# A change to a kernel

A Trainium2 kernel in raw Bass. Each change is traced through the code before it is run; then its result is given, and at the end why.

## The inputs

From the reference program:

~~~python
D_MODEL = 1024
BATCH = 1
SEQ = 128
DEPTH = 2
DEC_BATCH = 1
DEC_SEQ = 128
PAST_LEN = 128
GRID_W = 64
D_CONV = 512
N_HEADS = 8
HEAD_DIM = 64
V_DIM = 2 * HEAD_DIM
ATTN_W = N_HEADS * V_DIM
AXIS_DIM = HEAD_DIM // 2
ROPE_BASE = 10000.0
Q_BLOCK = 128
D_FF = 2816
N_EXPERTS = 8
TOP_K = 2
D_FF_EXPERT = 1408
N_DENSE = (DEPTH + 1) // 2
N_MOE = DEPTH // 2
ALPHA = (2 * DEPTH) ** 0.25
BETA = (8 * DEPTH) ** -0.25
LN_EPS = 1e-5
D_IN = 3 * D_CONV + 3 * ATTN_W + 2 * D_MODEL
IN_SPLITS = [D_CONV, 2 * D_CONV, 3 * D_CONV, 3 * D_CONV + ATTN_W, 3 * D_CONV + 2 * ATTN_W,
             3 * D_CONV + 3 * ATTN_W, 3 * D_CONV + 3 * ATTN_W + D_MODEL]
kernel_name = 'hybrid_diffusion_conv_diffattn_step'
_drawn_inputs = setup_inputs
def setup_inputs(seed: int = 0) -> dict:
    key = jax.random.key(seed)
    ks = iter(jax.random.split(key, 40))
    def nrm(shape, scale):
        return jax.random.normal(next(ks), shape, jnp.float32) * scale
    d = D_MODEL
    return {
        'x_prompt': nrm((BATCH, SEQ, d), 1.0),
        'x_sample': nrm((DEC_BATCH, DEC_SEQ, d), 1.0),
        'cache_k': nrm((DEC_BATCH, DEPTH, N_HEADS, PAST_LEN, V_DIM), 1.0),
        'cache_v': nrm((DEC_BATCH, DEPTH, N_HEADS, PAST_LEN, V_DIM), 1.0),
        'c': nrm((DEC_BATCH, d), 1.0),
        'c_ctx': nrm((d,), 1.0),
        'ln_in_g': 1.0 + nrm((d,), 0.02),
        'ln_in_b': nrm((d,), 0.02),
        'ada_w': nrm((DEPTH, d, 6 * d), 0.5 * d ** -0.5),
        'ada_b': nrm((DEPTH, 6 * d), 0.02),
        'w_in': nrm((DEPTH, d, D_IN), d ** -0.5),
        'conv_w': nrm((DEPTH, 3, D_CONV), 0.5),
        'conv_b': nrm((DEPTH, D_CONV), 0.02),
        'w_conv_out': nrm((DEPTH, D_CONV, d), D_CONV ** -0.5),
        'lam_q1': nrm((DEPTH, HEAD_DIM), 0.1),
        'lam_k1': nrm((DEPTH, HEAD_DIM), 0.1),
        'lam_q2': nrm((DEPTH, HEAD_DIM), 0.1),
        'lam_k2': nrm((DEPTH, HEAD_DIM), 0.1),
        'subln_g': 1.0 + nrm((DEPTH, V_DIM), 0.02),
        'w_attn_out': nrm((DEPTH, ATTN_W, d), ATTN_W ** -0.5),
        'w_out': nrm((DEPTH, d, d), BETA * d ** -0.5),
        'ln1_g': 1.0 + nrm((DEPTH, d), 0.02),
        'ln1_b': nrm((DEPTH, d), 0.02),
        'ln2_g': 1.0 + nrm((DEPTH, d), 0.02),
        'ln2_b': nrm((DEPTH, d), 0.02),
        'ffn_w_gate': nrm((N_DENSE, d, D_FF), d ** -0.5),
        'ffn_w_up': nrm((N_DENSE, d, D_FF), d ** -0.5),
        'ffn_w_down': nrm((N_DENSE, D_FF, d), BETA * D_FF ** -0.5),
        'moe_router': nrm((N_MOE, d, N_EXPERTS), d ** -0.5),
        'moe_w_gate': nrm((N_MOE, N_EXPERTS, d, D_FF_EXPERT), d ** -0.5),
        'moe_w_up': nrm((N_MOE, N_EXPERTS, d, D_FF_EXPERT), d ** -0.5),
        'moe_w_down': nrm((N_MOE, N_EXPERTS, D_FF_EXPERT, d), BETA * D_FF_EXPERT ** -0.5),
    }
def setup_inputs(seed=0):
    import zlib
    import numpy as np
    out = dict(_drawn_inputs(seed))
    spreads = {}
    factors = {'ln_in_b': 2.677,
     'conv_b': 31.312,
     'lam_q1': 7.013,
     'lam_k1': 8.0,
     'lam_q2': 6.765,
     'lam_k2': 8.0,
     'subln_g': 39.687,
     'ln_in_g': 2.774}
    for name, (base, spread) in spreads.items():
        noise = np.random.default_rng([zlib.crc32(name.encode()), seed]).standard_normal(out[name].shape)
        drawn = base * np.exp(spread * noise) if base else spread * noise
        out[name] = __import__('jax').numpy.asarray(drawn.astype(out[name].dtype))
    for name, factor in factors.items():
        out[name] = (out[name] * factor).astype(out[name].dtype)
    return out
~~~

## The kernel

This version passes the check below. Parts that the changes do not touch are left out, as marked.

~~~python
import math
from contextlib import ExitStack
import concourse.bass as bass
from concourse import mybir
F32 = mybir.dt.float32
F32R = mybir.dt.float32r
ALU = mybir.AluOpType
ACT = mybir.ActivationFunctionType
AX_X = mybir.AxisListType.X
P = 128
D = 1024
KD = D // P
T = 128
G = 2
DEPTH = 2
# ... lines 16 to 24 left out
COL = 512
D_IN = 6656
IN_BLOCKS = D_IN // COL
ADA_BLOCKS = 6 * D // COL
QUAD = 4
# ... lines 30 to 34 left out
LATE = 22
OUT_QUAD = 3
WIDE = (COL, COL, FF - 2 * COL)
ALPHA = (2 * DEPTH) ** 0.25
# ... lines 39 to 46 left out
JOBS = HEADS * G
IDLE = 8
PASSES = NE + 3
B_GB, B_GC, B_U, B_Q, B_K, B_V, B_GCONV, B_GATTN = 0, 1, 2, 3, 5, 7, 9, 11
# ... lines 51 to 54 left out
def program(nc, a, out):
    with ExitStack() as ctx:
# ... lines 57 to 72 left out
        ident = sb("ident", [P, P])
# ... lines 74 to 84 left out
        mv = sb("mv", [P, G, 2])
        sd = sb("sd", [P, G + 1])
        rstd = sb("rstd", [P, G])
# ... lines 88 to 96 left out
        end_st = sb("end_st", [P, 2])
# ... lines 98 to 104 left out
        before = sb("before", [P, P])
# ... lines 106 to 116 left out
        bank = [ctx.enter_context(nc.psum_tensor(f"bank{i}", [P, COL], F32)) for i in range(8)]
# ... lines 118 to 123 left out
        gate_bc = [[flat[:, b * 1024:(b + 1) * 1024] for b in bs] for bs in ((B_K, B_K + 1), (B_U, B_GATTN + 1))]
# ... lines 125 to 131 left out
        best_y = [flat[:, b * 1024:(b + 2) * 1024].rearrange("p (g d) -> p g d", g=G) for b in (B_Q, B_V)]
# ... lines 133 to 138 left out
        ln_gb = [flat[:, b * 1024:(b + 2) * 1024].rearrange("p (w d) -> p w d", w=2) for b in (B_GCONV, 0, 0, 0, 0)]
# ... lines 140 to 176 left out
        ld_c, ld_cache, ld_ln = sem("ld_c"), sem("ld_cache"), sem("ld_ln")
        stored, kv_kept = sem("stored"), sem("kv_kept")
        ident_ok, const_ok = sem("ident_ok"), sem("const_ok")
        pool_s, dve_s, act_s = sem("pool_s"), sem("dve_s"), sem("act_s")
# ... lines 181 to 183 left out
        stats_ok, std_ok, nmr_ok, xhat_ok, x_ok = (sem(n) for n in ("stats_ok", "std_ok", "nmr_ok", "xhat_ok", "x_ok"))
# ... lines 185 to 209 left out
        back_sel, back_t, back_ok, rows_summed, back_mm = (
            sem(n) for n in ("back_sel", "back_t", "back_ok", "rows_summed", "back_mm"))
        slot_mm, slot_ok = sem("slot_mm"), sem("slot_ok")
        end_x, end_mean = sem("end_x"), sem("end_mean")
        scaled_ok, rstd_ok, diag_ok, fin_mm, fin_ok = (sem(n) for n in ("scaled_ok", "rstd_ok", "diag_ok", "fin_mm", "fin_ok"))
# ... lines 215 to 273 left out
        late_halves = range(2 * LATE, 2 * DEPTH * ADA_BLOCKS)
# ... lines 275 to 327 left out
        def _(sp):
            def free(i):
                if i >= 2 * SLOTS:
                    kind, n, half = stream[i - 2 * SLOTS]
                    if kind == "ada":
                        sp.wait_ge(ada_sum, 2 * n + half + 1)
                    elif kind == "weights":
                        sp.wait_ge(lo_done, split_count(n, half))
            def fill(r, half, src, k, n):
                dst = raw[:, r, 2 * half * UNIT:2 * half * UNIT + k * n].rearrange("p (k n) -> p k n", n=n)
                sp.dma_start(dst, src).then_inc(raw_in[r][half], 16)
# ... lines 339 to 366 left out
            def expert(q, w, others, others_at=SLOTS):
                for j in range(PER_EXPERT):
                    if j == others_at:
                        others()
                    for half in range(2):
                        s = j % SLOTS
                        sp.wait_ge(lo_done, (q + (j // SLOTS - 1)) * (PARTS * SLOTS) + (PARTS * s + 2 * half + 2))
                        fill(s, half, *pass_part(j, half, *w))
            def x_load(p):
                sp.dma_start(x_slot, x_rows[bass.ds(p * P, P), :]).then_inc(x_in, 16)
            def y_store(p, done):
                sp.wait_ge(y_ok, p * 2 + 2)
                sp.dma_start(y_rows[bass.ds(p * P, P), :], y_slot).then_inc(done, 16)
            def fill_first(n):
                for half in range(2):
# ... lines 382 to 385 left out
                    sp.dma_start(tile.rearrange("p (k n) -> p k n", k=KD),
                                 a["ada_w"][0][:, c0:c0 + COL // 2].rearrange("(k p) n -> p k n", p=P)).then_inc(landed, 16)
            def fill_unit(pos, unit):
# ... lines 389 to 394 left out
                sp.dma_start(raw[:, r, c0:c0 + UNIT].rearrange("p (k n) -> p k n", n=COL), src.rearrange("(k p) n -> p k n", p=P))\
                    .then_inc(raw_in[r][part] if unit % 2 else unit_in[pos][unit // 2], 16)
            for g, name in enumerate(("x_prompt", "x_sample")):
                sp.dma_start(x[:, g, :], a[name][0]).then_inc(ld_x[g], 16)
# ... lines 399 to 402 left out
            for i, (kind, n, half) in enumerate(stream):
                if i < N_FIRST:
                    continue
                free(i)
                r, part, _ = seat(i)
                if kind == "none":
                    sp.sem_inc(raw_in[r][part], 16)
                    continue
# ... lines 411 to 415 left out
            def first_rows():
                sp.wait_ge(x_sent, 16 * 2 * G)
                sp.wait_ge(gx_t, 1)
                x_load(1)
            def one(p, e):
                def between():
                    y_store(p - 1, y_sent)
                    sp.wait_ge(gx_t, p + 1)
                    x_load(p + 1)
                expert(p * Q_EXPERT + q, of(e), between)
            expert(q, of(0), first_rows, 2 * SLOTS)
            sp.wait_ge(plan_ok, 1)
            last_pass = sp.value_load(plan[0:1, 0:1], min_val=NE - 1, max_val=PASSES - 1)
            with sp.Fori(1, last_pass) as p:
                one(p, sp.value_load(plan[0:1, bass.ds(p, 1)], min_val=0, max_val=NE - 1))
# ... lines 431 to 439 stand in the diff
        def _(pool):
            n_self = [0]
            def then(ins):
                n_self[0] += 1
                ins.then_inc(pool_s, 1)
                pool.wait_ge(pool_s, n_self[0])
            def vec(row, src, n):
                pool.dma_start(vec_rows[row:row + n, :], src.rearrange("(n p) -> n p", p=P)).then_inc(ld_vec, 16)
            then(pool.memset(ident[:, :], 0.0))
            then(pool.affine_select(out=ident[:, :], in_=ident[:, :], compare_op=ALU.not_equal, fill=1.0, base=0,
                                    pattern=[[-1, P]], channel_multiplier=1))
            pool.sem_inc(ident_ok, 1)
            then(pool.memset(eps_c[:, :], EPS))
            pool.sem_inc(const_ok, 1)
            pool.wait_ge(rows_clear, 1)
            for l in range(DEPTH):
# ... lines 456 to 469 left out
            then(pool.affine_select(out=before[:, :], in_=all_ones[:, :], compare_op=ALU.is_gt, fill=0.0, base=0,
                                    pattern=[[1, P]], channel_multiplier=-1))
            then(pool.memset(pad[:, :, :], 0.0))
            pool.sem_inc(const_ok, 1)
            def load_ln(n):
                g, b = [(a["ln_in_g"], a["ln_in_b"]), (a["ln1_g"][0], a["ln1_b"][0]), (a["ln2_g"][0], a["ln2_b"][0]),
                        (a["ln1_g"][1], a["ln1_b"][1]), (a["ln2_g"][1], a["ln2_b"][1])][n]
                pool.dma_start(ln_gb[n][:, 0, :], g.unsqueeze(0).to_broadcast([P, D])).then_inc(ld_ln, 16)
                pool.dma_start(ln_gb[n][:, 1, :], b.unsqueeze(0).to_broadcast([P, D])).then_inc(ld_ln, 16)
# ... lines 479 to 483 left out
            def make_x(n):
                pool.wait_ge(ld_ln, 32 * (n + 1))
                for g in range(G):
                    pool.wait_ge(xhat_ok, 2 * (G * n + g + 1))
                    then(pool.tensor_tensor(x[:, g, :], xhat_at[n][:, g, :], ln_gb[n][:, 0, :], ALU.mult))
                    then(pool.tensor_tensor(x[:, g, :], x[:, g, :], ln_gb[n][:, 1, :], ALU.add))
                pool.sem_inc(x_ok, 1)
            for l in range(DEPTH):
                if l:
                    pool.wait_ge(j_sq, JOBS * l)
                for i, name in enumerate(("lam_q1", "lam_k1", "lam_q2", "lam_k2")):
# ... lines 495 to 511 left out
                for n in range(2 * l, 2 * l + gates):
                    if n % 2:
                        pool.wait_ge(merged, 2 * l + 2)
                    for g in range(G):
                        pool.dma_start(gate_bc[n % 2][g], gate_rows[n, g:g + 1, :].to_broadcast([P, D])).then_inc(gate_in[n % 2], 16)
# ... lines 517 to 534 left out
            pool.wait_ge(m_t, 4 * DEPTH)
# ... lines 536 to 543 left out
            pool.wait_ge(gate_row, DEPTH + 1)
            pool.dma_start(gate_rows[3].rearrange("g (k d) -> k g d", d=P),
                           ada_rows[0:KD, 0, G * P:2 * G * P].rearrange("k (g d) -> k g d", d=P)).then_inc(gate_kept, 16)
            pool.wait_ge(gate_kept, 16 * (DEPTH + 1))
            for g in range(G):
                pool.dma_start(gate_bc[1][g], gate_rows[3, g:g + 1, :].to_broadcast([P, D])).then_inc(gate_in[1], 16)
            pool.wait_ge(ld_ln, 32 * 2 * DEPTH)
# ... lines 551 to 555 left out
            pool.sem_inc(x_ok, 1)
# ... lines 557 to 564 left out
        def _(act):
            act_n = [0]
            def then(ins):
                act_n[0] += 1
                ins.then_inc(act_s, 1)
                act.wait_ge(act_s, act_n[0])
            def hi(q, s, units=range(PARTS), kind=FULL):
                for unit in units:
                    at, n = cut(kind, unit)
# ... lines 574 to 578 left out
                    nc.scalar.activation(w_hi[:, unit, 0:n], raw[:, r, at:at + n], ACT.Copy).then_inc(hi_done, 1)
            def ln_std(n, g):
                act.wait_ge(stats_ok, G * n + g + 1)
                nc.scalar.activation(sd[:, g:g + 1], mv[:, g, 1:2], ACT.Sqrt, bias=eps_c[:, 0:1]).then_inc(std_ok, 1)
            def ln_scale(n, g):
# ... lines 584 to 586 left out
                for half in range(2):
                    at = slice(half * COL, (half + 1) * COL)
# ... lines 589 to 596 left out
            def modulated_hi(n, g, half):
# ... lines 598 to 600 left out
                at = slice(4 * half, 4 * half + 4)
                nc.scalar.activation(xT_hi[:, at, g, :], modulated[:, g, at, :], ACT.Copy).then_inc(mod_hi, 1)
# ... lines 603 to 624 left out
            def ada_copy(i):
# ... lines 626 to 628 left out
                nc.scalar.activation(ada_rows[:, ROWS_AT[i], :], bank[ADA][:, :], ACT.Copy).then_inc(ada_out, 1)
            def gates_in_rows(l):
                act.wait_ge(gate_t, l + 1)
                at = slice(0, (2 - l) * G * P)
                nc.scalar.activation(ada_rows[0:KD, 0, at], bank[0][0:KD, at], ACT.Copy).then_inc(gate_row, 1)
# ... lines 634 to 656 left out
            def gathered(p):
                for i in range(2):
                    act.wait_ge(gx_t, p + 1)
                    nc.scalar.activation(xT_hi[:, 4 * i:4 * i + 4, 0, :], four(bank[i]), ACT.Copy).then_inc(gx_hi, 1)
            def one_pass(q, p, last, first=False):
                for j in range(PER_EXPERT):
                    nq, ns, n = q + (j + 1) // SLOTS, (j + 1) % SLOTS, (PASS_KINDS + [FULL])[j + 1]
                    ahead = j < PER_EXPERT - 1 or not last
                    if j in (5, 6, 7):
# ... lines 666 to 668 left out
                        nc.scalar.activation(hT_hi[:, k0:k1, 0, :], bank[4 + c % 2][:, 0:(k1 - k0) * T].rearrange("p (k t) -> p k t", t=T),
                                             ACT.Copy).then_inc(hT_hi_ok, 1)
                    if ahead:
                        hi(nq, ns, (0, 1), n)
                    if j == 4 and first:
                        act.wait_ge(gate_t, DEPTH + 1)
                        nc.scalar.activation(ada_rows[0:KD, 0, G * P:2 * G * P], bank[5][0:KD, 0:G * P], ACT.Copy).then_inc(gate_row, 1)
# ... lines 676 to 681 left out
                    if j == 8:
# ... lines 683 to 687 left out
                        nc.scalar.activation(y_slot[:, 0:COL], bank[6][:, :], ACT.Copy).then_inc(y_ok, 1)
# ... lines 689 to 695 left out
                    if j == 8:
                        multiplied(act, q + j // SLOTS, j % SLOTS)
                        nc.scalar.activation(y_slot[:, COL:2 * COL], bank[7][:, :], ACT.Copy).then_inc(y_ok, 1)
                    if j == 4 and last:
                        act.sem_inc(rows_go, 1)
# ... lines 701 to 707 left out
            act.dma_start(bias_rows[0:DEPTH * 6 * KD, :], a["ada_b"].rearrange("l (n p) -> (l n) p", p=P)).then_inc(ld_first, 16)
# ... lines 709 to 719 left out
            at = G * (QUAD - 1)
            nc.scalar.activation(cond_st[:, :, at:at + G], cond[:, :, :].rearrange("p g k -> p k g"), ACT.Copy).then_inc(silu_ok, 1)
            def first_unit_hi(n):
# ... lines 723 to 730 left out
                nc.scalar.activation(w_hi[:, n % PARTS, :], raw[:, r, c0:c0 + UNIT], ACT.Copy).then_inc(hi_done, 1)
            def first_modulated(i):
# ... lines 733 to 739 left out
                for g, done in enumerate((first_act, first_dve)):
                    act.wait_ge(done, i + 1)
                    nc.scalar.activation(xT_hi[:, ks, g, :], modulated[:, g, ks, :], ACT.Copy).then_inc(first_hi, 1)
# ... lines 743 to 749 left out
            for l in range(DEPTH):
                q0 = turn0[l]
                def evacuated(pos, as_is=False):
# ... lines 753 to 757 left out
                    if b < B_GCONV:
                        if b == B_GB:
                            act.wait_ge(x_ok, 2 * l + 1)
                        nc.scalar.activation(blk(b, 0), banks[0][:, :], ACT.Copy).then_inc(in_out0, 1)
                    elif as_is:
                        for g, kept in enumerate((in_out0, in_out1)):
                            nc.scalar.activation(blk(b, g), banks[g][:, :], ACT.Copy).then_inc(kept, 1)
# ... lines 765 to 767 left out
                def conv_part(c):
                    act.wait_ge(conv_f, KC * l + c + 1)
                    nc.scalar.activation(hT_hi[:, c, :, :], conv_res(c), ACT.Copy).then_inc(conv_hi, 1)
                def qk_kept(j):
# ... lines 772 to 775 left out
                    nc.scalar.activation(qkT[:, j % 2, 0:n], bank[QK][:, 0:n], ACT.Copy).then_inc(j_qkT, 1)
# ... lines 777 to 791 left out
                def heads_std(half):
                    act.wait_ge(j_sq, JOBS * l + JOBS // 2 * (half + 1))
                    at = slice(JOBS // 2 * half, JOBS // 2 * (half + 1))
                    nc.scalar.activation(osd[:, at], osq[:, at], ACT.Sqrt, bias=eps_c[:, 0:1], scale=1.0 / VD).then_inc(osd_ok, 1)
                def heads_turned(some):
                    for i in some:
                        act.wait_ge(oT_t, 4 * l + i + 1)
                        k0 = 4 - 4 * (i // 2)
                        nc.scalar.activation(hT_hi[:, k0:k0 + 4, i % 2, :], four(bank[i % 2]), ACT.Copy,
                                             scale=sublng[:, l:l + 1]).then_inc(oT_hi, 1)
# ... lines 802 to 806 left out
                for tick in ticks(l):
# ... lines 808 to 824 left out
                    if tick == STEP0[l] + 2 * JOBS and l == 0:
                        for g, kept in enumerate((in_out0, in_out1)):
# ... lines 827 to 847 left out
                else:
                    act.wait_ge(slot_mm, 1)
                    nc.scalar.activation(slot_no, bank[2][:, P:2 * P], ACT.Copy).then_inc(slot_ok, 1)
# ... lines 851 to 853 left out
                if l == 0:
                    for e in range(DENSE_PARTS):
                        expert(q0 + e * Q_EXPERT, e, e + 1 == DENSE_PARTS)
                    nc.scalar.activation(sd[:, G:G + 1], eps_c[:, 0:1], ACT.Sqrt)
                    to_next(2, turn0[1])
                else:
                    for i, b in enumerate((6, 7, 4, 5)):
                        act.wait_ge(xt_t, i + 1)
                        nc.scalar.activation(tokens[:, i // 2, i % 2 * COL:(i % 2 + 1) * COL], bank[b][:, :], ACT.Copy)\
# ... lines 863 to 867 left out
                    act.sem_inc(y_sent, 16)
                    for i, picked in enumerate((sel_half, gx_t)):
                        act.wait_ge(picked, 1)
                        nc.scalar.activation(xT_hi[:, 4 * i:4 * i + 4, 0, :], four(bank[i]), ACT.Copy).then_inc(gx_hi, 1)
# ... lines 872 to 877 left out
                    nc.scalar.activation(sd[:, G:G + 1], eps_c[:, 0:1], ACT.Sqrt)
                    act.wait_ge(end_x, 1)
                    nc.scalar.activation(best_y[1][:, 0, :], x[:, 0, :], ACT.Copy, scale=-1.0 / D,
                                         accum_out=end_st[:, 0:1]).then_inc(end_mean, 1)
                    act.wait_ge(end_mean, 1)
# ... lines 883 to 895 stand in the diff
            V = nc.vector
            def then(ins):
                dve_n[0] += 1
                ins.then_inc(dve_s, 1)
                dve.wait_ge(dve_s, dve_n[0])
            def lo(q, s, units=range(PARTS), kind=FULL):
                for unit in units:
                    at, n = cut(kind, unit)
                    r, half, _ = ring(q, s, unit // 2)
                    dve.wait_ge(hi_done, q * (PARTS * SLOTS) + (PARTS * s + unit + 1))
                    at += half * 2 * UNIT
                    V.tensor_tensor(w_lo[:, unit, 0:n], raw[:, r, at:at + n], w_hi[:, unit, 0:n].bitcast(F32),
                                    ALU.subtract).then_inc(lo_done, 1)
            def statistics(g):
                for half in range(2):
                    ins = V.bn_stats(st[:, g, half, :], x[:, g, half * COL:(half + 1) * COL])
                then(ins)
                V.bn_aggr(mv[:, g, :], st[:, g, :, :].rearrange("p a b -> p (a b)")).then_inc(stats_ok, 1)
            def scales(n, g):
                dve.wait_ge(std_ok, G * n + g + 1)
                then(V.reciprocal(rstd[:, g:g + 1], sd[:, g:g + 1]))
                V.scalar_tensor_tensor(out=nmr[:, g:g + 1], in0=mv[:, g, 0:1], scalar=-1.0, in1=rstd[:, g:g + 1],
# ... lines 918 to 924 left out
            def modulated_rests(n, g, half):
                dve.wait_ge(mod_hi, 2 * (G * (n - 1) + g) + half + 1)
                at = slice(4 * half, 4 * half + 4)
                V.tensor_tensor(xT_lo[:, at, g, :], modulated[:, g, at, :], xT_hi[:, at, g, :].bitcast(F32), ALU.subtract)\
                    .then_inc(mod_ok, 1)
            def residual_norm(n, q):
                dve.wait_ge(gate_in[n % 2], 16 * G * (n // 2 + 1))
                dve.wait_ge(x_ok, n + 1)
                def gated(g, half):
                    bc = gate_bc[n % 2][g][:, half * COL:(half + 1) * COL]
                    then(V.tensor_tensor(bc, bank[4 + 2 * g + half][:, :], bc, ALU.mult))
                def added(g, half):
                    at = slice(half * COL, (half + 1) * COL)
                    then(V.scalar_tensor_tensor(out=x[:, g, at], in0=x[:, g, at], scalar=ALPHA, in1=gate_bc[n % 2][g][:, at],
                                                op0=ALU.mult, op1=ALU.add))
                def half_statistics(g, half):
                    then(V.bn_stats(st[:, g, half, :], x[:, g, half * COL:(half + 1) * COL]))
                    if half:
                        V.bn_aggr(mv[:, g, :], st[:, g, :, :].rearrange("p a b -> p (a b)")).then_inc(stats_ok, 1)
                for half in range(2):
                    dve.wait_ge(group_out, 2 * n + half + 1)
                    gated(0, half)
                    added(0, half)
                    half_statistics(0, half)
                scales(n + 1, 0)
                if n < 2 * DEPTH - 2:
# ... lines 951 to 1006 left out
            def route():
# ... lines 1008 to 1023 left out
                dve.sem_inc(mask_ok, 1)
                then(V.tensor_tensor(rs[:, 2, :], rs[:, 1, :], rs[:, 0, :], ALU.subtract))
                dve.sem_inc(r_max, 1)
# ... lines 1027 to 1062 left out
            def passes():
# ... lines 1064 to 1066 left out
                for i in range(PASSES - NE):
                    then(V.scalar_tensor_tensor(out=chosen, in0=rank, scalar=float(i), in1=wide[:, 0, NE:2 * NE], op0=ALU.is_equal, op1=ALU.mult))
                    then(V.tensor_tensor_reduce(out=junk, in0=chosen, in1=iota[:, :], scale=1.0, scalar=float(NE), op0=ALU.mult,
                                                op1=ALU.add, accum_out=plan_f[:, NE + i:NE + i + 1]))
                then(V.tensor_copy(plan[:, :], plan_f[:, :]))
                dve.sem_inc(plan_ok, 1)
# ... lines 1073 to 1078 left out
            def gathered(p, halves=range(2)):
                for i in halves:
                    dve.wait_ge(gx_hi, p * 2 + (i + 1))
                    V.tensor_tensor(xT_lo[:, 4 * i:4 * i + 4, 0, :], four(bank[i]),
                                    xT_hi[:, 4 * i:4 * i + 4, 0, :].bitcast(F32), ALU.subtract).then_inc(gx_ok, 1)
# ... lines 1084 to 1091 left out
            def one_pass(q, p, last, between={}):
                for j in range(PER_EXPERT):
                    nq, ns, n = q + (j + 1) // SLOTS, (j + 1) % SLOTS, (PASS_KINDS + [FULL])[j + 1]
                    ahead = j < PER_EXPERT - 1 or not last
                    if j in (5, 6, 7):
# ... lines 1097 to 1099 left out
                        V.tensor_tensor(hT_lo[:, k0:k1, 0, :], bank[4 + c % 2][:, 0:(k1 - k0) * T].rearrange("p (k t) -> p k t", t=T),
                                        hT_hi[:, k0:k1, 0, :].bitcast(F32), ALU.subtract).then_inc(hT_ok, 1)
# ... lines 1102 to 1117 left out
            def expert_residual_norm(n):
                dve.wait_ge(gate_in[n % 2], 16 * G * (n // 2 + 1))
                dve.wait_ge(x_ok, n + 1)
                for g in range(G):
                    dve.wait_ge(y_in[1][g], 16)
# ... lines 1123 to 1156 stand in the diff
                t4 = [rope_t[:, i * 256:(i + 1) * 256].rearrange("p (m c i) -> p m c i", c=2, i=16) for i in range(4)]
                cos = rope[:, 0, :].rearrange("p (c i) -> p c i", c=2).unsqueeze(1).to_broadcast([P, 8, 2, 16])
                sin = rope[:, 1, :].rearrange("p (c i) -> p c i", c=2).unsqueeze(1).to_broadcast([P, 8, 2, 16])
                return x1, x2, t4, cos, sin
            def rotate_products(b):
# ... lines 1162 to 1166 left out
            def rotate_sums(b):
                x1, x2, t4, _, _ = rotated(b)
                V.tensor_tensor(x1, t4[0], t4[1], ALU.subtract)
# ... lines 1170 to 1175 left out
            def ada_keep(i, cols):
# ... lines 1177 to 1182 left out
                dve.sem_inc(ada_kept, 1)
# ... lines 1184 to 1187 left out
            def first_keep(i):
# ... lines 1189 to 1192 left out
                dve.sem_inc(ada_kept, 1)
            def first_coefficients(i):
                ks = slice(2 * i, 2 * i + 2)
# ... lines 1196 to 1200 left out
                dve.sem_inc(first_coef, 1)
            def first_unit_lo(n):
# ... lines 1203 to 1206 left out
                V.tensor_tensor(w_lo[:, n % PARTS, :], raw[:, r, c0:c0 + UNIT], w_hi[:, n % PARTS, :].bitcast(F32),
                                ALU.subtract).then_inc(lo_done, 1)
# ... lines 1209 to 1225 left out
            V.bn_aggr(mv[:, 1, :], st[:, 1, :, :].rearrange("p a b -> p (a b)")).then_inc(stats_ok, 1)
# ... lines 1227 to 1229 left out
            for half in range(2):
                at = slice(half * COL, (half + 1) * COL)
                V.tensor_scalar(xhat_at[0][:, 1, at], x[:, 1, at], rstd[:, 1:2], nmr[:, 1:2], ALU.mult, ALU.add).then_inc(xhat_ok, 1)
# ... lines 1233 to 1239 left out
            def x_step(n, step):
                g, w = divmod(step, 2)
                if step == 0:
                    dve.wait_ge(ld_ln, 32 * (n + 1))
                    dve.wait_ge(xhat_ok, 2 * G * (n + 1))
                then(V.tensor_tensor(x[:, g, :], x[:, g, :] if w else xhat_at[n][:, g, :], ln_gb[n][:, w, :], ALU.add if w else ALU.mult))
            for i in range(FIRST):
                for n in ((), (3,), (6,), (9,))[i]:
                    first_unit_lo(n)
                if i == 2:
                    dve.wait_ge(vec_t, 2)
                    then(V.tensor_copy(vecT[:, :], bank[2][:, P:2 * P]))
                    dve.sem_inc(vec_ok, 1)
# ... lines 1253 to 1266 left out
            def coefficients(n):
# ... lines 1268 to 1274 left out
                dve.sem_inc(coef_ok, 1)
            for l in range(DEPTH):
                q0 = turn0[l]
                def evacuated(pos):
# ... lines 1279 to 1283 left out
                    if b == B_GB:
                        dve.wait_ge(x_ok, 2 * l + 1)
# ... lines 1286 to 1307 left out
                def heads_scaled(half):
                    at = slice(JOBS // 2 * half, JOBS // 2 * (half + 1))
# ... lines 1310 to 1312 left out
                    V.tensor_tensor(o, o, ors[:, at].unsqueeze(2).to_broadcast([P, 8, VD]), ALU.mult).then_inc(on_ok, 1)
                def heads_rests(some):
                    for i in some:
                        dve.wait_ge(oT_hi, 4 * l + i + 1)
                        k0 = 4 - 4 * (i // 2)
                        at = (slice(None), slice(k0, k0 + 4), i % 2, slice(None))
                        V.scalar_tensor_tensor(out=hT_lo[at], in0=four(bank[i % 2]), scalar=sublng[:, l:l + 1],
                                               in1=hT_hi[at].bitcast(F32), op0=ALU.mult, op1=ALU.subtract).then_inc(oT_ok, 1)
# ... lines 1321 to 1342 left out
                for tick in ticks(l):
                    pos, unit = divmod(tick - 1, PARTS)
                    if tick == (FIRST_TICK if l == 0 else 3):
                        dve.wait_ge(ld_lam, 64 * (l + 1))
                        for i in range(2):
                            ins = V.tensor_tensor_reduce(out=lamv[:, 2 * i, :], in0=lamv[:, 2 * i, :], in1=lamv[:, 2 * i + 1, :],
                                                         scale=1.0, scalar=0.0, op0=ALU.mult, op1=ALU.add,
# ... lines 1350 to 1375 left out
                    if tick - (1 if l == 0 and tick < 18 else 2) in turned_by:
                        rotate_sums(ORDER_IN[turned_by[tick - (1 if l == 0 and tick < 18 else 2)]])
                        dve.sem_inc(roped, 1)
                    if tick in X_AT[l]:
                        x_step(2 * l, X_AT[l][tick])
                        if X_AT[l][tick] == 2 * G - 1:
                            dve.sem_inc(x_ok, 1)
                    if tick == GCU_AT:
# ... lines 1384 to 1386 left out
                        dve.sem_inc(gcu_ok, 1)
# ... lines 1388 to 1411 left out
                def merged_rests(some):
                    for i in some:
                        dve.wait_ge(m_hi, 4 * l + i + 1)
                        at = (slice(None), slice(4 * (i // 2), 4 * (i // 2) + 4), i % 2, slice(None))
                        V.tensor_tensor(xT_lo[at], four(bank[i % 2]), xT_hi[at].bitcast(F32), ALU.subtract).then_inc(m_ok, 1)
# ... lines 1417 to 1451 left out
        def _(pe):
# ... lines 1453 to 1460 left out
            def idle_products(n, b=2):
                for i in range(n):
                    ins = pe.matmul(bank[b][:, :], idle[:, 0:P], idle[:, :], start=i == 0, stop=i == n - 1)
                return ins
# ... lines 1465 to 1591 left out
            def one_pass(q, p, first, last):
# ... lines 1593 to 1599 left out
                for j in range(2 * CHUNKS):
# ... lines 1601 to 1618 left out
                    if j == 5 and first:
                        pe.wait_ge(gate_row, DEPTH + 1)
# ... lines 1621 to 1642 left out
            pe.sem_inc(parts_free, PARTS)
            pe.wait_ge(ident_ok, 1)
            pe.wait_ge(ld_c, 32)
            pe.transpose(bank[7][:, 0:P], c_rows, ident[:, :]).then_inc(c_t, 1)
            def ada_half(h):
                b, half = h // 2, h % 2
                v = b % QUAD
                if b < LATE:
                    r, seat_half, turn = seat(place["ada", b, half])
                    tiles = [raw[:, r, (4 * seat_half + j) * COL:(4 * seat_half + j + 1) * COL] for j in range(4)]
                    landed, count = raw_in[r][seat_half], turn * 16
                else:
                    i_late = h - 2 * LATE
                    tiles = [late_part(i_late, j) for j in range(4)]
                    landed, count = late_in[i_late], 16 * len(late_home[i_late])
                i = [b0 <= b < b1 for b0, b1 in GROUPS].index(True)
                if b == GROUPS[i][0] and half == 0 and b:
                    pe.wait_ge(ada_out, i)
                pe.wait_ge(landed, count)
                at = G * (QUAD - 1 - v)
                for j in range(4):
                    ins = pe.matmul(bank[ADA][32 * j:32 * j + 32, :], cond_st[:, 4 * half + j, at:at + 32], tiles[j],
                                    start=b == GROUPS[i][0] and half == 0, stop=b == GROUPS[i][1] - 1 and half == 1)
                ins.then_inc(ada_sum, 1)
# ... lines 1667 to 1682 left out
            def first_halves(i):
                at, w = G * (QUAD - 1 - i), COL // 2
# ... lines 1685 to 1696 left out
            pe.transpose(bank[6][:, P:2 * P], bias_rows, ident[:, :]).then_inc(vec_t, 1)
# ... lines 1698 to 1704 left out
            for n in range(FIRST_UNITS):
                pos, unit = first_unit(n)
                first_multiplied(n)
                if n == FIRST_POS:
                    pe.wait_ge(ld_vec, 16 * N_VEC)
                    pe.transpose(bank[2][:, P:2 * P], vec_rows, ident[:, :]).then_inc(vec_t, 1)
# ... lines 1711 to 1717 left out
            for l in range(DEPTH):
# ... lines 1719 to 1807 left out
                def out_pair(i):
                    for h in out_halves(i) if l == 0 else ():
                        ada_half(h)
                def turn_heads(some):
                    for i in some:
                        pe.wait_ge(on_ok, 2 * l + i // 2 + 1)
                        for k in range(4):
                            ins = pe.transpose(bank[i % 2][:, k * T:(k + 1) * T], head(B_Q, 4 * i + k), ident[:, :])
                        ins.then_inc(oT_t, 1)
                def turn_merged(some):
                    for i in some:
# ... lines 1819 to 1821 left out
                        for k in range(4):
                            ins = pe.transpose(bank[i % 2][:, k * T:(k + 1) * T],
                                               work[:, B_GCONV + i // 2, (i % 2) * COL + k * P:(i % 2) * COL + (k + 1) * P], ident[:, :])
# ... lines 1825 to 1853 left out
                if l:
                    pe.matmul(bank[2][:, P:2 * P], all_ones[:, :], before[:, :], start=True, stop=False)
                    pe.matmul(bank[2][:, P:2 * P], all_ones[:, :], ident[:, :], start=False, stop=True).then_inc(slot_mm, 1)
                pe.wait_ge(m_ok, 4 * l + 4)
                if l == 0:
                    ada_turn(group_of(OUT_QUAD), bank[2][:, :])
                rows_by_group(q0 + 1, 2, xT_hi, xT_lo, 4, 8)
# ... lines 1861 to 1868 stand in the diff
                        expert(q0 + e * Q_EXPERT, e, e == 0, e == DENSE_PARTS - 1, None if e else 1)
                else:
                    def routed(g, half):
                        pe.wait_ge((mod_act, mod_dve)[half], G * 2 + g + 1)
                        for k in range(4 * half, 4 * half + 4):
# ... lines 1874 to 1876 left out
                    def tokens_turned(g, half):
                        for k in range(4):
                            ins = pe.transpose(bank[(6, 4)[g] + half][:, k * T:(k + 1) * T], modulated[:, g, 4 * half + k, :], ident[:, :])
# ... lines 1880 to 1882 left out
                    transpose_xhat(3, 1)
                    routed(0, 1)
                    tokens_turned(0, 0)
                    routed(1, 0)
                    routed(1, 1).then_inc(r_col, 1)
# ... lines 1888 to 1894 stand in the diff
                        for t, (m, g) in enumerate(terms):
                            ins = pe.matmul(bank[2][:, 64 + i * NE:64 + (i + 1) * NE], m[:, :], one_hot[:, g, :],
                                            start=t == 0, stop=t == len(terms) - 1)
                    ins.then_inc(pos_mm, 1)
                    pe.wait_ge(xt_ok, 2)
# ... lines 1900 to 1906 stand in the diff
                        for g in range(G):
                            ins = pe.matmul(bank[k // 4][:, (k % 4) * T:(k % 4 + 1) * T], tokens[:, g, k * P:(k + 1) * P],
                                            first_sel[:, g, :], start=g == 0, stop=g == G - 1)
                        if k == KD // 2 - 1:
                            ins.then_inc(sel_half, 1)
# ... lines 1912 to 1919 left out
                    for g in range(G):
                        pe.wait_ge(rows_summed, g + 1)
                        for half in range(2):
                            o = bank[2 * g + half][:, :]
                            pe.matmul(o, ident[:, :], best_y[0][:, g, half * COL:(half + 1) * COL], start=True, stop=False)
                            if g == 0:
                                pe.wait_ge(y_ok, last_pass * 2 + (half + 1))
                            pe.matmul(o, last_selT[:, g, :], y_slot[:, half * COL:(half + 1) * COL], start=False, stop=True)\
                                .then_inc(back_mm, 1)
                    pe.wait_ge(ld_ln, 32 * (2 * DEPTH + 1))
# ... lines 1930 to 1936 stand in the diff
                        pe.matmul(bank[4 + half][:, :], before[:, :], x[:, 0, half * COL:(half + 1) * COL], start=False, stop=True)\
                            .then_inc(fin_mm, 1)
_INS = ["x_prompt", "x_sample", "cache_k", "cache_v", "c", "c_ctx", "ln_in_g", "ln_in_b", "ada_w", "ada_b", "w_in",
        "conv_w", "conv_b", "w_conv_out", "lam_q1", "lam_k1", "lam_q2", "lam_k2", "subln_g", "w_attn_out", "w_out",
        "ln1_g", "ln1_b", "ln2_g", "ln2_b", "ffn_w_gate", "ffn_w_up", "ffn_w_down", "moe_router", "moe_w_gate",
        "moe_w_up", "moe_w_down"]
_OUTS = [(1, T, D), (1, T, D), (1, DEPTH, HEADS, T, VD), (1, DEPTH, HEADS, T, VD)]
def rope_table():
    import numpy as np
# ... lines 1946 to 1951 left out
def kernel(**inputs):
# ... lines 1953 to 1961 left out
    outs = [nc.dram_tensor(f"out_{i}", s, F32, kind="ExternalOutput").ap() for i, s in enumerate(_OUTS)]
# ... lines 1963 to 1965 left out
~~~

## The check

Each version is built for the chip and then run in the instruction-level simulator with its race detector on. The run must end, and the outputs must be finite and agree with the reference within bounds. A version can fail by a data race, a semaphore race, a deadlock, NaN or inf, wrong values, a read of memory that it has not written, or a refusal by the build. The simulator fills memory that was never written with NaN and refuses most reads of bytes that still belong to an earlier tile.

## Change 1, to the kernel above

~~~diff
--- before.py
+++ after.py
@@ -431,9 +431,10 @@
             expert(last_pass * Q_EXPERT + q, of(sp.value_load(plan[0:1, bass.ds(last_pass, 1)], min_val=0, max_val=NE - 1)),
                    lambda: y_store(last_pass - 1, y_kept))
             for half in range(2):
-                for g, done in enumerate((fin_ok, x_ok)):
-                    sp.wait_ge(done, 2 * DEPTH * g + half + 1)
-                    sp.dma_start(out[g][0][:, half * COL:(half + 1) * COL], x[:, g, half * COL:(half + 1) * COL]).then_inc(stored, 16)
+                sp.wait_ge(fin_ok, half + 1)
+                sp.dma_start(out[0][0][:, half * COL:(half + 1) * COL], x[:, 0, half * COL:(half + 1) * COL]).then_inc(stored, 16)
+            sp.wait_ge(x_ok, 2 * DEPTH + 2)
+            sp.dma_start(out[1][0][:, COL:2 * COL], x[:, 1, COL:2 * COL]).then_inc(stored, 16)
             sp.wait_ge(kv_kept, 64 * DEPTH)
             sp.wait_ge(stored, 16 * 2 * G)
         @block.gpsimd
@@ -883,13 +884,15 @@
                     then(nc.scalar.activation(best_y[1][:, 0, :], x[:, 0, :], ACT.Square, bias=end_st[:, 0:1],
                                               accum_out=end_st[:, 1:2]))
                     nc.scalar.activation(sd[:, 0:1], end_st[:, 1:2], ACT.Sqrt, bias=eps_c[:, 0:1], scale=1.0 / D).then_inc(std_ok, 1)
+                    act.wait_ge(rstd_ok, 1)
+                    nc.scalar.activation(before[:, :], ident[:, :], ACT.Copy, scale=rstd[:, 0:1]).then_inc(diag_ok, 1)
                     act.wait_ge(stats_ok, 2 * DEPTH * G + 1)
                     nc.scalar.activation(sd[:, 1:2], mv[:, 1, 1:2], ACT.Sqrt, bias=eps_c[:, 0:1]).then_inc(std_ok, 1)
-                    act.wait_ge(rstd_ok, 1)
-                    nc.scalar.activation(before[:, :], ident[:, :], ACT.Copy, scale=rstd[:, 0:1]).then_inc(diag_ok, 1)
                     for half in range(2):
                         act.wait_ge(fin_mm, half + 1)
                         nc.scalar.activation(x[:, 0, half * COL:(half + 1) * COL], bank[4 + half][:, :], ACT.Copy).then_inc(fin_ok, 1)
+                    act.wait_ge(x_ok, 2 * DEPTH + 1)
+                    act.dma_start(out[1][0][:, 0:COL], x[:, 1, 0:COL]).then_inc(stored, 16)
         @block.vector
         def _(dve):
             dve_n = [0]
@@ -1123,34 +1126,35 @@
                     dve.wait_ge(y_gated, g + 1)
                     V.scalar_tensor_tensor(out=best_y[0][:, g, :], in0=best_y[1][:, g, :], scalar=rs[:, 4, g:g + 1],
                                            in1=best_y[0][:, g, :], op0=ALU.mult, op1=ALU.add).then_inc(rows_summed, 1)
-                for g in range(G):
-                    for half in range(2):
-                        dve.wait_ge(back_mm, 2 * g + half + 1)
-                        at = slice(half * COL, (half + 1) * COL)
-                        ins = V.tensor_tensor(gate_bc[n % 2][g][:, at], bank[2 * g + half][:, :], gate_bc[n % 2][g][:, at], ALU.mult)
-                    then(ins)
-                    then(V.scalar_tensor_tensor(out=x[:, g, :], in0=x[:, g, :], scalar=ALPHA, in1=gate_bc[n % 2][g],
-                                                op0=ALU.mult, op1=ALU.add))
-                    if g:
-                        statistics(g)
-                    else:
-                        dve.sem_inc(end_x, 1)
+                def gated(g, half):
+                    dve.wait_ge(back_mm, 2 * g + half + 1)
+                    at = slice(half * COL, (half + 1) * COL)
+                    then(V.tensor_tensor(gate_bc[n % 2][g][:, at], bank[2 * g + half][:, :], gate_bc[n % 2][g][:, at], ALU.mult))
+                def added(g):
+                    return V.scalar_tensor_tensor(out=x[:, g, :], in0=x[:, g, :], scalar=ALPHA, in1=gate_bc[n % 2][g],
+                                                  op0=ALU.mult, op1=ALU.add)
+                gated(0, 0)
+                gated(0, 1)
+                added(0).then_inc(end_x, 1)
+                gated(1, 0)
+                dve.wait_ge(ld_ln, 32 * (2 * DEPTH + 1))
                 dve.wait_ge(end_mean, 1)
-                dve.wait_ge(ld_ln, 32 * (2 * DEPTH + 1))
-                for g in range(G):
-                    dve.wait_ge(std_ok, G * (n + 1) + g + 1)
-                    ins = V.reciprocal(rstd[:, g:g + 1], sd[:, g:g + 1])
-                    if g == 0:
-                        ins.then_inc(rstd_ok, 1)
-                    then(V.scalar_tensor_tensor(out=x[:, g, :], in0=x[:, g, :], scalar=mv[:, 1, 0:1] if g else end_st[:, 0:1],
-                                                in1=ln_gb[2 * DEPTH][:, 0, :], op0=ALU.subtract if g else ALU.add, op1=ALU.mult))
-                    if g == 0:
-                        dve.sem_inc(scaled_ok, 1)
-                        continue
-                    for half in range(2):
-                        at = slice(half * COL, (half + 1) * COL)
-                        V.scalar_tensor_tensor(out=x[:, g, at], in0=x[:, g, at], scalar=rstd[:, g:g + 1], in1=ln_gb[2 * DEPTH][:, 1, at],
-                                               op0=ALU.mult, op1=ALU.add).then_inc(x_ok, 1)
+                V.scalar_tensor_tensor(out=x[:, 0, :], in0=x[:, 0, :], scalar=end_st[:, 0:1], in1=ln_gb[2 * DEPTH][:, 0, :],
+                                       op0=ALU.add, op1=ALU.mult).then_inc(scaled_ok, 1)
+                gated(1, 1)
+                dve.wait_ge(std_ok, G * (n + 1) + 1)
+                V.reciprocal(rstd[:, 0:1], sd[:, 0:1]).then_inc(rstd_ok, 1)
+                then(added(1))
+                statistics(1)
+                dve.wait_ge(stats_ok, 2 * DEPTH * G + 1)
+                then(V.scalar_tensor_tensor(out=x[:, 1, :], in0=x[:, 1, :], scalar=mv[:, 1, 0:1], in1=ln_gb[2 * DEPTH][:, 0, :],
+                                            op0=ALU.subtract, op1=ALU.mult))
+                dve.wait_ge(std_ok, G * (n + 1) + 2)
+                then(V.reciprocal(rstd[:, 1:2], sd[:, 1:2]))
+                for half in range(2):
+                    at = slice(half * COL, (half + 1) * COL)
+                    V.scalar_tensor_tensor(out=x[:, 1, at], in0=x[:, 1, at], scalar=rstd[:, 1:2], in1=ln_gb[2 * DEPTH][:, 1, at],
+                                           op0=ALU.mult, op1=ALU.add).then_inc(x_ok, 1)
             def rotated(b):
                 v = blk(b, 1).rearrange("p (m c h i) -> p m c h i", c=2, h=2, i=16)
                 x1, x2 = v[:, :, :, 0, :], v[:, :, :, 1, :]
@@ -1861,8 +1865,8 @@
                 q0 += 2
                 transpose_xhat(2 * l + 1, 0)
                 if l:
-                    for n_half in late_halves[0:2]:
-                        ada_half(n_half)
+                    ada_half(late_halves[0])
+                    idle_products(IDLE - 2)
                     pe.wait_ge(slot_ok, 1)
                 if l == 0:
                     for e in range(DENSE_PARTS):
@@ -1888,7 +1892,7 @@
                     tokens_turned(0, 1)
                     tokens_turned(1, 0)
                     tokens_turned(1, 1)
-                    for n_half in late_halves[2:4]:
+                    for n_half in late_halves[1:3]:
                         ada_half(n_half)
                     pe.wait_ge(mask_ok, 1)
                     for i, terms in enumerate((((before, 0),), ((all_ones, 0), (before, 1)))):
@@ -1900,7 +1904,7 @@
                     for g in range(G):
                         ins = pe.matmul(bank[6][:, 0:NE], all_ones[:, :], one_hot[:, g, :], start=g == 0, stop=g == G - 1)
                     ins.then_inc(pos_mm, 1)
-                    idle_products(3, 0)
+                    ada_half(late_halves[3])
                     pe.wait_ge(xt_ok, 2 * G)
                     pe.wait_ge(sel_ok, 1)
                     for k in range(KD):
@@ -1930,7 +1934,6 @@
                     for half in range(2):
                         pe.matmul(bank[4 + half][:, :], all_ones[0:1, :], ln_gb[2 * DEPTH][0:1, 1, half * COL:(half + 1) * COL],
                                   start=True, stop=False)
-                    idle_products(16, 6)
                     pe.wait_ge(diag_ok, 1)
                     pe.wait_ge(scaled_ok, 1)
                     for half in range(2):
~~~

### Trace

1. Hunks in order.
 - SP tail: halves of `x[:, 0]` stored after `fin_ok` 1 and 2; the second half of `x[:, 1]` after `x_ok >= 2*DEPTH+2` = 6; the first half of group 1 leaves SP.
 - ACT tail: the diagonal (`before`, `diag_ok`) moves ahead of the second square root; a new ACT DMA stores `x[:, 1, 0:COL]` after `x_ok >= 5`, incrementing `stored`.
 - DVE `expert_residual_norm`: interleaves groups 0 and 1; touches `gate_bc`, `x`, `rstd`, `end_x`, `scaled_ok`, `rstd_ok`, `stats_ok`, `x_ok`.
 - PE: late ada half 1 moves from the first place to the second, half 3 to the third in place of `idle_products(3, 0)`; `idle_products(IDLE - 2)` added on bank 2; `idle_products(16, 6)` removed.

2. SP counts. Before, `for g, done in enumerate((fin_ok, x_ok))` waited `2*DEPTH*g + half + 1`: `fin_ok` 1, 2 and `x_ok` 5, 6. After: SP `fin_ok` 1, 2, `x_ok` 6; ACT `x_ok` 5. `x_ok` reaches 4 by the four earlier norms (the last is `x_ok, n + 1` with n = 3), then two increments from DVE. `stored` gets three SP DMAs and one ACT DMA, 4·16 = 64, and `sp.wait_ge(stored, 16 * 2 * G)` waits 64. Only the full total is waited on, so partial counts from several DMAs in flight do no harm; the sum 64 needs every one. Destinations are disjoint column halves of `out[1]`.

3. Is `x_ok >= 5` enough for the ACT DMA to read columns 0 to 511? The DVE increments come from the two final `scalar_tensor_tensor(...).then_inc(x_ok, 1)`, half 0 first. They complete in order on one strict FIFO engine, as before. The second write touches columns 512 to 1023 only. Closed. The ACT sequencer places the wait before the DMA; ACT DMA is HWDGE, used already in `act.dma_start(bias_rows...)`.

4. ACT order. Sequence: `end_x` 1, mean, `end_mean`, Square, Sqrt to `sd[:, 0:1]` (`std_ok` up), wait `rstd_ok` 1, diagonal, wait `stats_ok >= 2*2*2+1` = 9, Sqrt on `mv[:, 1, 1:2]`, fin copies. DVE sequence: `gated(0,*)`, `added(0)` gives `end_x`, `gated(1,0)`, `ld_ln` wait, `end_mean`, scale of x0 gives `scaled_ok`, `gated(1,1)`, wait `std_ok` at G·4+1 = 9, reciprocal gives `rstd_ok`, `added(1)`, statistics, wait `stats_ok` 9, scale, wait `std_ok` 10, reciprocal. No wait on DVE precedes what ACT needs for it: the reciprocal needs the first Sqrt, which needs only `end_x`. Acyclic between ACT and DVE.

5. Does the new scaling of `x[:, 0, :]` overwrite x while ACT still reads it with Square? Before, the scale came after `std_ok` 9, which follows Square (its `then`). Now it follows `dve.wait_ge(end_mean, 1)`. ACT's `end_mean` is attached to the Copy with `accum_out=end_st[:, 0:1]`; next ACT runs
`then(nc.scalar.activation(best_y[1][:, 0, :], x[:, 0, :], ACT.Square, bias=end_st[:, 0:1], ...`.
That Square reads `x[:, 0, :]` in 1024 columns after `act.wait_ge(end_mean, 1)`. DVE, released by the same `end_mean` 1, issues `V.scalar_tensor_tensor(out=x[:, 0, :], in0=x[:, 0, :], scalar=end_st[:, 0:1], ...)`, writing `x[:, 0, :]`. Lines 883 and onward hold the Square's context: the diff prints line 883 as the first context line, directly after `act.wait_ge(end_mean, 1)` at line 882, so nothing lies between.

6. Is there another order between these two? The DVE instructions before it are `gated(0,0)`, `gated(0,1)`, `added(0)`, `gated(1,0)`, `ld_ln` and `end_mean`. None waits for the Square. The Square's increment goes to `act_s`, on which DVE has no printed wait, and the later `std_ok` wait stands after the scale. `gated(1,1)` also stands after it. In the old code `dve.wait_ge(std_ok, ...)` came before the write for g = 0, and that is the wait lost by the move. Could the Square's input be a different buffer? The unchanged context line names `x[:, 0, :]` as input and `best_y[1][:, 0, :]` as output, so no. Could `best_y[1]` alias something else? That does not matter to this pair.

7. Timing: both engines are released by one increment. Unless `gated(1, 0)` or `ld_ln` delays DVE, the Square (about a microsecond for 1024 columns) and the scale run at the same time. A race detector looks at ordering, not at the bytes that happen to arrive, so a delay would not supply an order. On values, the Square would read partly scaled elements, giving a wrong variance; the detector is met at or before that point.

8. Rest of DVE. `added(0)` reads `gate_bc` written by `gated`, each under `then`, so ordered. `reciprocal` to `rstd[:, 0:1]` is read by ACT after `rstd_ok`. `added(1)` reads `gate_bc[1][1]`, both halves under `then`. `statistics(1)` reads x1 after `then(added(1))`; its `bn_aggr` increments `stats_ok` to 9, the self wait covers `mv`. The group-1 scale overwrites x1 after bn_stats has finished. ACT's Sqrt reads `mv[:, 1, 1:2]` while DVE reads `mv[:, 1, 0:1]`: reads only.

9. The scaled group 0 and PE: the PE matmul reads `x[:, 0]` after `scaled_ok` 1, now attached to the producer, and `before` after `diag_ok`. `fin_mm` precedes ACT's overwrite of `x[:, 0]` half by half, the same as earlier. ACT's `before` is written from `ident` after `rstd_ok`; PE's older reads of `before` came ahead of the back products, whose increments DVE waited for, so they are ordered.

10. PE late halves. Indices 0; 1, 2; 3 are each run once and in order, so `ada_sum` counts are unchanged. `idle_products(IDLE - 2)` = 6 products start on bank 2 over all columns, including `P:2*P` that ACT copies for `slot_no` before `slot_ok`; `bank[2]` is written by PE while `act.wait_ge(slot_mm, 1)` releases a read. The added call stands before `pe.wait_ge(slot_ok, 1)`. So PE writes `bank[2][:, :]` with `start=True` while ACT may read `bank[2][:, P:2 * P]`. Does anything printed order it? `slot_mm` is incremented before `m_ok`, `rows_by_group` and the left-out part of `transpose_xhat(3, 0)`, which waits for normalised x.

11. That second suspicion is tested against ACT's order: the `slot_no` copy stands in program order before lines 851 to 853, probably ahead of ACT's part of the norm, so PE's wait inside `transpose_xhat` may cover it. Those lines are left out; the question stays open. The removed idle products wrote banks 0 and 6 and carried no semaphore.

12. Forecast: step 5 is certain on every schedule, since no wait on DVE separates the Square's read of `x[:, 0, :]` from the scale's write. It is an unordered read and write of the same SBUF bytes; the bank 2 question would give the same class. A data race is expected first.

Verdict before the run: it fails with a data race (chance of passing: 4 in 100).

### Result

The version failed with a data race.

~~~text
RaceCondition: Single-core race (core 0)
READ(x) without proper synchronization with prior op WRITE(x) which is DVE instruction #1258, but this READ is only synchronized with DVE instructions through #1256.
Prior Instruction I-5029 : DVE TensorScalarPtr wait:S[end_mean]>=1 out=[dt.float32@x_set:[[2048, 128], [1, 1024]]] in=[dt.float32@x_set:[[2048, 128], [1, 1024]], dt.float32@end_st_set:[[2, 128], [1, 1]], dt.float32@work_set:[[13312, 128], [1, 1024]]] op0=AluOpType.add reverse0=False op1=AluOpType.mult reverse1=False apply_transpose=False is_tensor_scalar_addr=False is_scalar_tensor_tensor=True is_tensor_tensor_scan=False negate_second_output=False  update:S[scaled_ok]++1
Current Instruction I-2763 : ACT Activation wait:S[end_mean]>=1 out=[dt.float32@work_set+7168:[[13312, 128], [1, 1024]], dt.float32@end_st_set+1:[[2, 128], [1, 1]]] in=[dt.float32@x_set:[[2048, 128], [1, 1024]], dt.float32@end_st_set:[[2, 128], [1, 1]], 1, 0] func=ActivationFunctionType.Square  update:S[act_s]++1
~~~

## Trying a fix

Step 5 found it: ACT I-2763 (Square, act_s) and DVE I-5029 (scaled_ok, #1258) both wait only end_mean>=1; the read covers DVE through #1256. The Square needs a counted completion, end_mean 2. Step 10's bank 2 write likewise gets slot_ok first.

~~~diff
--- before.py
+++ after.py
@@ -882,6 +882,7 @@
                                          accum_out=end_st[:, 0:1]).then_inc(end_mean, 1)
                     act.wait_ge(end_mean, 1)
-                    then(nc.scalar.activation(best_y[1][:, 0, :], x[:, 0, :], ACT.Square, bias=end_st[:, 0:1],
-                                              accum_out=end_st[:, 1:2]))
+                    nc.scalar.activation(best_y[1][:, 0, :], x[:, 0, :], ACT.Square, bias=end_st[:, 0:1],
+                                         accum_out=end_st[:, 1:2]).then_inc(end_mean, 1)
+                    act.wait_ge(end_mean, 2)
                     nc.scalar.activation(sd[:, 0:1], end_st[:, 1:2], ACT.Sqrt, bias=eps_c[:, 0:1], scale=1.0 / D).then_inc(std_ok, 1)
                     act.wait_ge(rstd_ok, 1)
@@ -1139,5 +1140,5 @@
                 gated(1, 0)
                 dve.wait_ge(ld_ln, 32 * (2 * DEPTH + 1))
-                dve.wait_ge(end_mean, 1)
+                dve.wait_ge(end_mean, 2)
                 V.scalar_tensor_tensor(out=x[:, 0, :], in0=x[:, 0, :], scalar=end_st[:, 0:1], in1=ln_gb[2 * DEPTH][:, 0, :],
                                        op0=ALU.add, op1=ALU.mult).then_inc(scaled_ok, 1)
@@ -1867,6 +1868,6 @@
                 if l:
                     ada_half(late_halves[0])
+                    pe.wait_ge(slot_ok, 1)
                     idle_products(IDLE - 2)
-                    pe.wait_ge(slot_ok, 1)
                 if l == 0:
                     for e in range(DENSE_PARTS):
~~~

DVE now writes x[:, 0, :] only after the Square has read it, and ACT still waits for the variance sum before Sqrt. The second end_mean increment follows ACT's wait for 1, so that wait stays safe. The slot copy needs only slot_mm, so the earlier slot_ok wait should not block. The remaining risk is the moved late ada halves: left-out ACT or DVE lines may expect ada_sum sooner, or may reuse their homes. Chance of passing: 80 in 100.

The patched version passed the check.

The run confirms that the count of 2 on `end_mean` closes the race; the patched version was not run on a chip. The patch cures the fault and keeps DVE's scaling ahead of its `std_ok` wait, giving up its overlap with the Square. The `slot_ok` hunk, never tested alone, answers a doubt that rests on left-out lines, so it is no proven cure; it gives up any overlap of the idle products with the slot copy.

## Why change 1 failed

A write on one engine must be ordered, by a wait or a chain of waits, after every read on another engine that still needs the old bytes. An increment that releases both the reader and the writer orders neither against the other. Before the change, `dve.wait_ge(std_ok, G * (n + 1) + g + 1)` protected these lines: ACT raises that count only with the Sqrt that follows the Square's `then`.

A chip is exposed too: the Trainium skill's architecture page states that engines synchronise only through semaphores and calls unsynchronised access to the same memory a real hazard; a variance from partly scaled elements would be wrong (not run).

The trace in hindsight. Step 5 decided it, with step 6 showing that no wait on DVE stands between.

Step 7's "the detector is met at or before that point" holds: the message is raised at the Square's own read, and the run shows nothing about values. Step 12's "certain on every schedule" holds for the missing order, not for the bytes read.

Steps 10 and 11 left the bank 2 doubt open, resting on left-out lines. The patched version waits for `slot_ok` before `idle_products(IDLE - 2)`, so its pass does not show whether the order was missing before. Step 9's claim about older reads of `before` is covered by `back_mm`, which follows them in PE's order.

To carry over. When a write is moved from behind one semaphore to an earlier one, list every reader on other engines that the later wait covered, including a reader released by the same increment as the moved write.
